# A change to a kernel

A Trainium2 kernel in raw Bass. Each change is traced through the code before it is run; then its result is given, and at the end why.

## The inputs

From the reference program:

~~~python
D_MODEL = 1024
BATCH = 1
SEQ = 256
DEPTH = 2
CONV_CH = D_MODEL // 2
CONV_WIDTH = 31
SB_HEADS = 8
SB_HEAD_DIM = 64
SB_WIDTH = SB_HEADS * SB_HEAD_DIM
Q_BLOCK = 128
EV_IN = 2 * CONV_CH + 3 * SB_WIDTH
EV_OUT_IN = CONV_CH + SB_WIDTH
LRU_WIDTH = D_MODEL
LRU_BLOCKS = 8
LRU_BLOCK_SIZE = LRU_WIDTH // LRU_BLOCKS
LRU_CONV_WIDTH = 4
LRU_C = 8.0
N_GROUPS = 4
EXPERTS_PER_GROUP = 4
N_EXPERTS = N_GROUPS * EXPERTS_PER_GROUP
TOP_K = 2
GROUP_SCORE_K = 2
D_FF_EXPERT = 512
MOE_BLOCK = 128
N_EVEN = (DEPTH + 1) // 2
N_ODD = DEPTH // 2
EPS = 1e-6
GRID_W = 64
CTX_LEN = 256
HEAD_DIM = 64
BLOCK = 128
WINDOW = 128
A_HEADS = 4
A_KV_HEADS = 2
B_HEADS = 4
B_KV_HEADS = 2
C_HEADS = 8
C_Q_RANK = 256
C_KV_RANK = 128
C_NOPE_DIM = 64
C_ROPE_DIM = 32
C_V_DIM = 64
D_MIX = (A_HEADS + B_HEADS) * HEAD_DIM + C_HEADS * C_V_DIM
D_FF = 4 * D_MODEL
ROPE_THETA = 10000.0
NORM_EPS = 1e-6
NEG_INF = -1e30
DEEPNORM_ALPHA = (2 * DEPTH) ** 0.25
DEEPNORM_BETA = (8 * DEPTH) ** -0.25
def setup_inputs(seed=0):
    out = dict(first_inputs(seed))
    for name, value in second_inputs(seed + 1).items():
        if name != "x":
            out[name + "_2"] = value
    return out
def setup_inputs(seed=0):
    import zlib
    import numpy as np
    out = dict(_drawn_inputs(seed))
    spreads = {}
    factors = {'ev_dw_b': 3.266,
     'ev_ln_g': 3.429,
     'ev_ln_b': 5.492,
     'ev_q_g': 2.865,
     'ev_k_g': 4.342,
     'od_conv_b': 2.675,
     'od_rg_b': 8.0,
     'od_ig_b': 4.665,
     'ctx_2': 6.501,
     'c_ctx_2': 2.748,
     'b_mod_2': 7.107,
     'sink_a_2': 64.0,
     'q_norm_b_2': 8.0,
     'k_norm_b_2': 8.0,
     'mla_q_norm_2': 8.0,
     'mla_kv_norm_2': 8.0,
     'w_uq_2': 5.377,
     'w_uk_2': 5.838}
    for name, (base, spread) in spreads.items():
        noise = np.random.default_rng([zlib.crc32(name.encode()), seed]).standard_normal(out[name].shape)
        drawn = base * np.exp(spread * noise) if base else spread * noise
        out[name] = __import__('jax').numpy.asarray(drawn.astype(out[name].dtype))
    for name, factor in factors.items():
        out[name] = (out[name] * factor).astype(out[name].dtype)
    return out
~~~

## The kernel

This version passes the check below. Parts that the changes do not touch are left out, as marked.

~~~python
import math
from contextlib import ExitStack
import numpy as np
import concourse.bass as bass
from concourse import mybir
P = 128
CW = 2048
NSLOT = 8
NCHUNK = 24 * 4 + 14 + 13 + 2 * 96 + 2 * 44
CAP = 128
EPS = 1e-6
ALPHA = 4.0 ** 0.25
# ... lines 13 to 37 left out
    def put(name, a):
        o, w = COFF[name]
        c[:a.shape[0], o:o + a.shape[1]] = a
# ... lines 41 to 96 left out
        assert self.real or key not in self.at
        self.at[key] = (e, self.n[e])
        return self.sem[e]
    def pe(self, *key):
        return self._name("pe", key)
    def dve(self, *key):
        return self._name("dve", key)
    def act(self, *key):
        return self._name("act", key)
    def pool(self, *key):
        return self._name("pool", key)
# ... lines 108 to 111 left out
    def wait_ge(self, eng, *key):
        if self.real:
            self._ge(eng, *self.at[key])
# ... lines 115 to 120 left out
        self.had = {k: v for k, v in self.had.items() if k[0] != id(eng)}
class Rota:
    def __init__(self, banks, before=None):
# ... lines 124 to 131 stand in the diff
ALU, ACT, AX = mybir.AluOpType, mybir.ActivationFunctionType, mybir.AxisListType
MUL, ADD, MAX, MIN, SUB = ALU.mult, ALU.add, ALU.max, ALU.min, ALU.subtract
WORK = 24640
MW = 2560
EXPERT = (("w1", 0), ("w3", 0), ("w1", 1), ("w3", 1), ("w2", 0), ("w2", 1))
def k8(ap, n):
    return ap.rearrange("p (k n) -> p k n", n=n)
def bc(ap, n):
    return ap.unsqueeze(1).broadcast_to([ap.shape[0], n, ap.shape[1]])
def build(nc, d):
    plan, freed = [], []
    with ExitStack() as ctx:
        big = [("HH", 8 * 512), ("work", WORK)] + [(f"ring{i}", CW) for i in range(NSLOT)]
        def sb(name, n):
            return ctx.enter_context(nc.sbuf_tensor(name, [P, n], F32))
        with ExitStack() as first:
            HHt, work, *ring = [first.enter_context(nc.sbuf_tensor(n, [P, w], F32)) for n, w in big]
        halves = {n: ctx.enter_context(nc.sbuf_tensor(n + "_halves", [P, w], R)) for n, w in big}
# ... lines 150 to 157 left out
        bank = [ctx.enter_context(nc.psum_tensor(f"bank{i}", [P, 512], F32)) for i in range(8)]
# ... lines 159 to 162 left out
        s_more = [ctx.enter_context(nc.semaphore(f"s_more{i}")) for i in range(4)]
# ... lines 164 to 168 left out
        HH = k8(HHt[:, :], 512)
# ... lines 170 to 175 left out
        def con_(name, rows=slice(0, P), a=0, b=None):
            o, w = COFF[name]
            return con[rows, o + a:o + (w if b is None else b)]
        ident, ones = con_("ident"), con_("ones")
        def r_(ap):
            return halves[ap.tensor.name][:, ap.offset:ap.offset + ap.shape[1]]
        def area(start):
            at = [start]
            def wk(n):
                at[0] += n
                return work[:, at[0] - n:at[0]]
            return wk, at
        def chunk(st, *key):
            plan.append(key)
            freed.append((st, ("used", key)))
        def ring_of(key):
            return ring[place[key] % NSLOT][:, :]
# ... lines 193 to 195 left out
        def mms(pe, out, pairs):
            for i, (l, r) in enumerate(pairs):
                t = pe.matmul(out, l, r, start=i == 0, stop=i == len(pairs) - 1)
            return t
        def mm3(pe, out, l, r, start, stop):
            pe.matmul(out, l[0], r[0], start=start, stop=False)
            pe.matmul(out, l[0], r[1], start=False, stop=False)
            return pe.matmul(out, l[1], r[0], start=False, stop=stop)
        def bank_of(pe, st, rota, *key):
            b, before = rota.of[key]
            if before is not None and before[0] == "mod":
                st.bg.wait_mod(pe, before[1])
            elif before is not None:
                st.wait_ge(pe, "evicted", before)
            return bank[b]
        class Modulation:
# ... lines 212 to 217 left out
            def plan(self, s):
                g, r = divmod(s, 11)
                if g < 3 and r == 0:
                    chunk(self.st, self.which, self.l, 0, g)
                if g < 3 and 1 <= r < 8:
                    chunk(self.st, self.which, self.l, r, g)
# ... lines 224 to 277 left out
        class Norm:
# ... lines 279 to 300 left out
            def dve(self, dve):
                st, s0, mod = self.st, self.s0, self.M.mod
# ... lines 303 to 324 left out
        class Even:
            def __init__(self, bg):
                self.st, self.bg = stage("even"), bg
                wk, _ = area(MW)
# ... lines 329 to 549 left out
                        dve.scalar_tensor_tensor(out=s, in0=z[:, 0:384], scalar=0.0, in1=self.az[i % 3], op0=MAX, op1=ADD).then_inc(st.dve("evicted", ("z", i)), 1)
# ... lines 551 to 577 left out
        class Out:
# ... lines 579 to 609 left out
            def dve(self, dve):
                st, mod = self.st, self.M.mod
                for j in range(4):
# ... lines 613 to 615 left out
                    st.wait_ge(dve, "used", (self.key, j))
# ... lines 617 to 627 left out
            def wait_ge(self, eng, key):
                self.st.wait_ge(eng, key)
        class Moe:
            def __init__(self, l, bg, M):
# ... lines 632 to 695 stand in the diff
                    loaded(act, key)
# ... lines 697 to 733 stand in the diff
                for i in range(4):
                    self.st.wait_ge(pe, "zero", i)
                for o in range(8):
                    pe.matmul(self.Y[o], yh[:, o, :], r_(pt), start=False, stop=False, skip_group_check=True)
                    t = pe.matmul(self.Y[o], yl[:, o, :], r_(pt), start=False, stop=last, skip_group_check=True)
                t.then_inc(st.pe("scatter", e), 1)
            def pe_turn(self, pe, st, ro, e):
                b = bank_of(pe, st, ro, "turn", e)
                st.wait_ge(pe, "a", e)
# ... lines 743 to 748 stand in the diff
                for t2 in range(2):
                    for k in range(8):
# ... lines 751 to 753 left out
                for i in range(4):
                    a, h = divmod(i, 2)
                    b = bank_of(pe, st, self.ro, "rows", i)
                    for k in range(4):
                        t = pe.transpose(b[:, P * k:P * k + P], H1[:, 4 * h + k, P * a:P * a + P], ident)
                    t.then_inc(st.pe("rows", i), 1)
                bP, mask = bank[5], self.mask
                st.wait_ge(pe, "mask")
                pe.matmul(bP[:, 0:16], con_("strict"), mask[:, 0:16], start=True, stop=True)
# ... lines 763 to 801 stand in the diff
                with pe.Else():
                    self.pe_more(pe)
                self.after_more(pe)
# ... lines 805 to 813 stand in the diff
                            n = 6 * e + 2 * j + i
                            w = k8(self.buf[n % 2], 512)
                            pe.wait_ge(s_more[2 * self.l + n % 2], 16 * (n // 2 + 1))
                            for h in range(2):
                                st.wait_ge(pe, "evicted", ("gather", e, h))
                            for k in range(4):
                                t = pe.matmul(b[:, :], x[:, 4 * j + k, :], w[:, k, :], start=j == k == 0, stop=j == 1 and k == 3)
                            t.then_inc(st.pe("used", n), 1)
                    self.pe_turn(pe, st, ro, e)
                    for j in range(2):
                        n = 6 * e + 4 + j
                        w = k8(self.buf[n % 2], 512)
                        b = bank_of(pe, st, ro, "down", e, j)
                        pe.wait_ge(s_more[2 * self.l + n % 2], 16 * (n // 2 + 1))
                        st.wait_ge(pe, "evicted", ("turn", e))
                        mms(pe, b[:, :], [(a[:, f, :], w[:, f, :]) for f in range(4)]).then_inc(st.pe("used", n), 1)
# ... lines 830 to 840 stand in the diff
                    regs[id(eng)] = [eng.alloc_register(f"n{i}_{len(regs)}") for i in range(4)]
                r = regs[id(eng)]
# ... lines 843 to 847 left out
            def act_spread(self, act, st, ro, e, pt, g):
                b = bank[ro.of["spread", e][0]]
                st.wait_ge(act, "spread", e)
# ... lines 851 to 854 left out
                act.activation(r_(pt), b[:, 0:256], ACT.Copy).then_inc(st.act("PT", e), 1)
                act.activation(g[:, 0:1], b[:, 256:257], ACT.Copy).then_inc(st.act("evicted", ("spread", e)), 1)
            def act_silu(self, act, st, ro, e, used):
                st.wait_ge(act, "used", used)
                if e > 0:
                    st.wait_ge(act, "a", e - 1)
                act.activation(self.sl, bank[ro.of["w1", e][0]][:, :], ACT.Silu).then_inc(st.act("evicted", ("w1", e)), 1)
            def act_y(self, act, st, ro, e, j, used, g):
                c = slice(512 * j, 512 * j + 512)
                st.wait_ge(act, "used", used)
                st.wait_ge(act, "evicted", ("spread", e))
# ... lines 866 to 908 stand in the diff
                with act.Else():
                    self.act_more(act)
# ... lines 911 to 921 stand in the diff
                    self.act_spread(act, st, ro, e, self.PT[0], self.g[0])
                    for n in range(4):
                        load(6 * e + n + 2)
                    self.act_silu(act, st, ro, e, 6 * e + 2)
# ... lines 926 to 950 stand in the diff
                if e > 0:
                    st.wait_ge(dve, "turn", e - 1)
                dve.tensor_tensor(self.ag, self.sl, bank[ro.of["w3", e][0]][:, :], MUL).then_inc(st.dve("a", e), 1)
                st.at["evicted", ("w3", e)] = st.at["a", e]
            def dve_y(self, dve, st, ro, e, j, g):
                c = slice(512 * j, 512 * j + 512)
                st.wait_ge(dve, "yh", e, j)
                dve.scalar_tensor_tensor(out=r_(self.yg[1][:, c]), in0=bank[ro.of["down", e, j][0]][:, :], scalar=g[:, 0:1],
                                         in1=r_(self.yg[0][:, c]).bitcast(F32), op0=MUL, op1=SUB).then_inc(st.dve("evicted", ("down", e, j)), 1)
# ... lines 960 to 970 left out
                dve.tensor_tensor(x2, x2, lt, MUL).then_inc(st.dve(name, "first"), 1)
# ... lines 972 to 978 left out
            def route(self, dve):
# ... lines 980 to 982 left out
                def a2(ap):
                    return ap.rearrange("p (a e) -> p a e", a=2)
                sc, bi, top, sel, gate, mask, pq = self.sc, self.bi, self.top, self.sel, self.gate, self.mask, self.pq
# ... lines 986 to 999 left out
                dve.tensor_reduce(den, a2(sel), AX.X, ADD).then_inc(st.dve("den"), 1)
# ... lines 1001 to 1003 left out
                dve.tensor_tensor(a2(gate), a2(sel), rden.unsqueeze(2).broadcast_to([P, 2, 16]), MUL).then_inc(st.dve("gates"), 1)
                bP = bank[5]
                st.wait_ge(dve, "ranks")
                dve.scalar_tensor_tensor(out=pq, in0=bP[:, 0:32], scalar=1.0, in1=mask, op0=ADD, op1=MUL).then_inc(st.dve("places"), 1)
                dve.tensor_reduce(den[0:1, 0:1], bP[0:1, 32:48], AX.X, MAX).then_inc(st.dve("most"), 1)
                st.wait_ge(dve, "most")
                dve.tensor_copy(cnt[0:1, 0:4], den[0:1, 0:1].broadcast_to([1, 4])).then_inc(st.dve("counts"), 1)
            def dve(self, dve, end):
# ... lines 1012 to 1048 stand in the diff
                with dve.Else():
                    self.dve_more(dve)
                self.after_more(dve)
                self.more.wait_end(dve)
# ... lines 1053 to 1062 stand in the diff
                    self.dve_times(dve, st, ro, e, 6 * e + 3)
                    st.wait_ge(dve, "turn", e)
                    dve.tensor_copy(self.aT[0], bank[ro.of["turn", e][0]][:, :]).then_inc(st.dve("evicted", ("turn", e)), 1)
                    for j in range(2):
                        self.dve_y(dve, st, ro, e, j, self.g[0])
        regs = {}
        class Odd:
            def __init__(self):
                self.st = stage("odd")
                wk, _ = area(MW)
# ... lines 1073 to 1199 left out
        class Mix:
            def __init__(self, l, M, bg):
# ... lines 1202 to 1204 left out
                wk, at = area(0)
# ... lines 1206 to 1219 left out
                order = [("fc1", 0)]
# ... lines 1221 to 1225 left out
                wk, at = area(self.base)
# ... lines 1227 to 1310 left out
            def split_act(self, act, i):
                if i < 6:
                    st = self.st
                    loaded(act, self.win[i])
                    if i >= 3:
                        st.wait_ge(act, "used", self.win[i - 3])
                    act.activation(r_(self.wbuf[i % 3]), ring_of(self.win[i]), ACT.Copy).then_inc(st.act("high", i), 1)
            def split_dve(self, dve, i):
                if i < 6:
                    st = self.st
                    st.wait_ge(dve, "high", i)
                    dve.tensor_tensor(r_(ring_of(self.win[i])), ring_of(self.win[i]), r_(self.wbuf[i % 3]).bitcast(F32), SUB).then_inc(st.dve("low", i), 1)
# ... lines 1323 to 1333 left out
                eng.tensor_tensor(r_(self.X[1][:, c]), self.X[1][:, c], r_(self.X[0][:, c]).bitcast(F32), SUB).then_inc(name("xl", k), 1)
            def pool(self, pool):
                st = self.st
                for k in range(0, 8, 2):
                    self.low_x(pool, st.pool, k)
                st.wait_ge(pool, "rope", "kr")
                st.wait_ge(pool, "proj", "vB")
                pool.tensor_copy(self.rows32(self.kC), bc(self.rows32(self.kr), 8)).then_inc(st.pool("shared keys"), 1)
# ... lines 1342 to 1344 left out
            def pe_proj(self, pe, name, w, m, n):
# ... lines 1346 to 1348 left out
                wh, wl = self.cut_w(w)
                xh, xl = [k8(r_(a), 512) for a in self.X]
# ... lines 1351 to 1360 left out
            def pe_part(self, pe, name, part):
# ... lines 1362 to 1365 left out
                sq, t1, _ = self.scr_of(name)
# ... lines 1367 to 1389 left out
            def pe(self, pe):
# ... lines 1391 to 1424 left out
                for i in range(N + 3):
                    if i < N:
# ... lines 1427 to 1429 left out
                        if h < 8:
                            g, rows = h % 4, slice(64 * (h % 4 // 2), 64 * (h % 4 // 2) + 64)
# ... lines 1432 to 1572 left out
            def dve_h(self, dve):
                st, mod = self.st, self.M.mod
# ... lines 1575 to 1587 left out
            def rope(self, dve, name, q, b):
                st = self.st
                _, t1, t2 = self.scr_of(name)
# ... lines 1591 to 1638 left out
            def dve(self, dve):
                st, l = self.st, self.l
                dve.tensor_scalar(small[:, 0:1], par_(f"qn{l}"), 0.125, None, MUL).then_inc(st.dve("gq"), 1)
                for ev in self.events:
# ... lines 1643 to 1651 left out
                    elif ev[0] == "rot":
                        h, rr = ev[1], slice(64, 96)
                        _, t1, t2 = self.scr_of(("rot", h))
# ... lines 1655 to 1686 left out
                                dve.tensor_copy(s[:, 0:n], b[:, 0:n]).then_inc(st.dve("evicted", ("s", i)), 1)
# ... lines 1688 to 1731 left out
            def feed(self):
                if self.fed < len(self.w):
                    chunk(self.st, *self.w[self.fed])
                    self.fed += 1
# ... lines 1736 to 1761 left out
            def split_dve(self, dve, i):
                if i < len(self.w):
                    st = self.st
                    st.wait_ge(dve, "high", i)
                    dve.tensor_tensor(r_(ring_of(self.w[i])), ring_of(self.w[i]), r_(self.buf[i % 3]).bitcast(F32), SUB).then_inc(st.dve("low", i), 1)
            def weight(self, i, c):
                return [k8(r_(a), c) for a in (self.buf[i % 3], ring_of(self.w[i]))]
# ... lines 1769 to 1981 left out
            def pool(self, pool):
                st, n = self.st, self.n
                for k in range(8):
                    c = slice(512 * k, 512 * k + n)
                    st.wait_ge(pool, "xh", k)
                    pool.tensor_tensor(r_(self.X[1][:, c]), self.X[1][:, c], r_(self.X[0][:, c]).bitcast(F32), SUB).then_inc(st.pool("xl", k), 1)
# ... lines 1988 to 2010 left out
        place = {key: i for i, key in enumerate(plan)}
# ... lines 2012 to 2023 left out
                sp.dma_start(ring[i % NSLOT][:, :], d["ws"][i]).then_inc(slot_sem[i % NSLOT], 16)
# ... lines 2025 to 2114 left out
        for st in stages.values():
# ... lines 2116 to 2133 left out
def lay_out(x, plan):
# ... lines 2135 to 2141 left out
    X = {k: f(v) for k, v in x.items()}
# ... lines 2143 to 2181 left out
    ws = np.zeros((len(plan), P, CW), np.float32)
    for i, key in enumerate(plan):
# ... lines 2184 to 2187 left out
    def put(name, a):
        o, w = POFF[name]
        par[:, o:o + w] = a
# ... lines 2191 to 2233 left out
    plan = build(nc, d)
# ... lines 2235 to 2238 left out
~~~

## The check

Each version is built for the chip and then run in the instruction-level simulator with its race detector on. The run must end, and the outputs must be finite and agree with the reference within bounds. A version can fail by a data race, a semaphore race, a deadlock, NaN or inf, wrong values, a read of memory that it has not written, or a refusal by the build. The simulator fills memory that was never written with NaN and refuses most reads of bytes that still belong to an earlier tile.

## Change 1, to the kernel above

~~~diff
--- before.py
+++ after.py
@@ -124,8 +124,9 @@
         self.banks, self.i, self.of = banks, 0, {}
         self.held = dict(before.held) if before else {}
     def take(self, *key):
-        b = self.banks[self.i % len(self.banks)]
+        self.put(self.banks[self.i % len(self.banks)], *key)
         self.i += 1
+    def put(self, b, *key):
         self.of[key] = (b, self.held.get(b))
         self.held[b] = key
 F32, R = mybir.dt.float32, mybir.dt.float32r
@@ -632,64 +633,74 @@
                 self.l, self.st, self.more, self.bg, self.M = l, stage(f"moe{l}"), stage(f"more{l}"), bg, M
                 self.st.bg = bg
                 wk, at = area(MW)
+                self.rows = [k8(work[:, 0:2048], 1024), HH]
+                self.rowsr = [k8(r_(work[:, 0:2048]), 1024), k8(halves["HH"][:, :], 512)]
+                self.sl = work[:, 2048:2560]
                 self.sc, self.bi, self.top, self.sel, self.gate, self.mask, self.pq = [wk(32) for _ in range(7)]
                 self.c1, self.c2 = wk(128), wk(128)
                 self.gs, self.gsel, self.den, self.rden = wk(8), wk(8), wk(2), wk(2)
-                self.rows = k8(work[:, 0:2048], 1024)
-                self.Pm = [k8(wk(2 * CAP), CAP) for _ in range(2)]
+                self.Pm = [wk(4 * CAP) for _ in range(2)]
                 self.PT = [wk(256) for _ in range(2)]
                 self.g = [wk(2) for _ in range(2)]
-                self.xg = [(wk(1024), wk(1024)) for _ in range(2)]
+                self.xg = [(wk(1024), wk(1024)) for _ in range(3)]
                 self.yg = (wk(1024), wk(1024))
-                self.sl, self.ag, self.aT = wk(512), wk(512), (wk(512), wk(512))
+                self.ag, self.aT = wk(512), (wk(512), wk(512))
                 assert at[0] <= WORK - 5 * CW
                 self.buf = [work[:, WORK - CW * (i + 1):WORK - CW * i] for i in range(5)]
-                self.w = [(n, l, e, j) for e in range(16) for n, j in EXPERT]
                 self.Y = [bank[4 + i // 2][:, 256 * (i % 2):256 * (i % 2) + 256] for i in range(8)]
-                fed = [0]
-                def feed():
-                    if fed[0] < 96:
-                        chunk(self.st, *self.w[fed[0]])
-                        fed[0] += 1
-                for _ in range(4):
-                    feed()
+                self.w, self.first = [], []
+                for e in range(17):
+                    self.first.append(len(self.w))
+                    if e < 16:
+                        self.w += [(n, l, e, j) for n in ("w1", "w3") for j in range(2)]
+                    if e > 0:
+                        self.w += [("w2", l, e - 1, j) for j in range(2)]
+                for e in range(17):
+                    for i, key in enumerate(self.w[self.first[e]:(self.first + [96])[e + 1]]):
+                        chunk(self.st, *key)
+                        if i in (0, 3):
+                            bg.plan(2 * e + (i > 0))
                 ro = self.ro = Rota([2, 3, 0, 1])
                 for i in range(4):
                     ro.take("rows", i)
-                self.plan_ahead(ro, 0)
-                for e in range(16):
-                    bg.plan(2 * e)
-                    self.plan_bg(ro, 2 * e)
-                    ro.take("w1", e)
-                    ro.take("w3", e)
-                    for _ in range(4):
-                        feed()
-                    ro.take("turn", e)
-                    bg.plan(2 * e + 1)
-                    self.plan_bg(ro, 2 * e + 1)
-                    if e < 15:
-                        self.plan_ahead(ro, e + 1)
-                    for j in range(2):
-                        ro.take("down", e, j)
-                        feed()
-                self.plan_bg(ro, 32)
+                for i in range(8):
+                    ro.put(i % 4, "fill", 0, i // 4, i % 4)
+                for e in range(17):
+                    if e < 16:
+                        ro.put(0, "w1", e)
+                    if e > 0:
+                        ro.put(2, "turn", e - 1)
+                    if e < 16:
+                        ro.put(3, "spread", e)
+                    for g in self.flushed(e):
+                        ro.put(3, "mod", g)
+                    if e < 16:
+                        ro.put(1, "w3", e)
+                    n = self.ahead(e)
+                    if n:
+                        ro.put(0, "fill", *n, 0)
+                        ro.put(0, "fill", *n, 1)
+                    if e > 0:
+                        ro.put(2, "down", e - 1, 0)
+                    if n:
+                        ro.put(0, "fill", *n, 2)
+                    if e > 0:
+                        ro.put(3, "down", e - 1, 1)
+                    if n:
+                        ro.put(1, "fill", *n, 3)
                 mo = self.mo = Rota([2, 3, 0, 1])
                 for e in range(16):
-                    self.plan_ahead(mo, e)
+                    mo.take("gather", e, 0)
+                    mo.take("gather", e, 1)
+                    mo.take("spread", e)
                     for key in (("w1", e), ("w3", e), ("turn", e), ("down", e, 0), ("down", e, 1)):
                         mo.take(*key)
-            def plan_ahead(self, ro, e):
-                ro.take("gather", e, 0)
-                ro.take("gather", e, 1)
-                ro.take("spread", e)
-            def plan_bg(self, ro, s):
-                g, r = divmod(s, 11)
-                if r == 10:
-                    ro.take("mod", g)
+            def ahead(self, e):
+                return (e // 2 + 1, e % 2) if e < 14 else None
+            def flushed(self, e):
+                return [s // 11 for s in (2 * e, 2 * e + 1) if s % 11 == 10 and s < 33]
             def mod_bank(self, g):
-                return bank[self.ro.of["mod", g][0]]
-            def cut(self, pair, c):
-                return [k8(r_(a), c) for a in pair]
+                return bank[3][:, 320:352]
             def split_act(self, act, i):
                 if i < 96:
                     st, key = self.st, self.w[i]
@@ -697,37 +708,45 @@
                     if i >= 5:
                         st.wait_ge(act, "used", self.w[i - 5])
                     act.activation(r_(self.buf[i % 5]), ring_of(key), ACT.Copy).then_inc(st.act("high", i), 1)
-            def split_low(self, eng, name, i):
-                st, key = self.st, self.w[i]
-                st.wait_ge(eng, "high", i)
-                eng.tensor_tensor(r_(ring_of(key)), ring_of(key), r_(self.buf[i % 5]).bitcast(F32), SUB).then_inc(name("low", i), 1)
             def split_dve(self, dve, i):
-                if i < 96 and i % 2 == 0:
-                    self.split_low(dve, self.st.dve, i)
+                if i < 96:
+                    st, key = self.st, self.w[i]
+                    st.wait_ge(dve, "high", i)
+                    dve.tensor_tensor(r_(ring_of(key)), ring_of(key), r_(self.buf[i % 5]).bitcast(F32), SUB).then_inc(st.dve("low", i), 1)
             def pool(self, pool):
+                st = self.st
                 for i in range(1, 96, 2):
-                    self.split_low(pool, self.st.pool, i)
+                    key = self.w[i]
+                    st.wait_ge(pool, "high", i)
+                    for q in range(4):
+                        c = slice(512 * q, 512 * q + 512)
+                        w = ring_of(key)[:, c]
+                        t = pool.tensor_tensor(r_(w), w, r_(self.buf[i % 5][:, c]).bitcast(F32), SUB)
+                    t.then_inc(st.pool("low", i), 1)
             def weight(self, i):
                 return [k8(r_(a), 512) for a in (self.buf[i % 5], ring_of(self.w[i]))]
-            def pe_gather(self, pe, st, ro, e, pm, whole=False):
-                rows = self.rows
-                if e == 0 and not whole:
-                    for i in range(4):
-                        st.wait_ge(pe, "evicted", ("rows", i))
-                for h in range(2):
-                    b = bank_of(pe, st, ro, "gather", e, h)
-                    st.wait_ge(pe, "pick", e)
-                    for k in range(4):
-                        o = 4 * h + k
-                        t = mms(pe, b[:, P * k:P * k + P], [(rows[:, a, P * o:P * o + P], pm[:, a, :]) for a in range(2)])
-                    t.then_inc(st.pe("gather", e, h), 1)
+            def row_block(self, views, part, a, o):
+                if part == 0:
+                    return views[0][:, a, P * o:P * o + P]
+                b = 8 * a + o
+                return views[1][:, b // 2, P * (b % 2):P * (b % 2) + P]
+            def pe_fill(self, pe, p, half, i):
+                st = self.st
+                b = bank_of(pe, st, self.ro, "fill", p, half, i)
+                st.wait_ge(pe, "pick", p)
+                pm = k8(r_(self.Pm[p % 2]), 2 * CAP)
+                for k in range(2):
+                    o = 4 * half + 2 * (i % 2) + k
+                    t = mms(pe, b[:, 256 * k:256 * k + 256], [(self.row_block(self.rowsr, i // 2, a, o), pm[:, a, :]) for a in range(2)])
+                t.then_inc(st.pe("fill", p, half, i), 1)
+            def pe_spread(self, pe, st, ro, e, pm):
                 b = bank_of(pe, st, ro, "spread", e)
                 for a in range(2):
-                    pe.transpose(b[:, P * a:P * a + P], pm[:, a, :], ident)
+                    pe.transpose(b[:, P * a:P * a + P], pm[a], ident)
                 self.st.wait_ge(pe, "gates")
-                mms(pe, b[:, 256:257], [(pm[:, a, :], self.gate[:, 16 * a + e:16 * a + e + 1]) for a in range(2)]).then_inc(st.pe("spread", e), 1)
+                mms(pe, b[:, 256:257], [(pm[a], self.gate[:, 16 * a + e:16 * a + e + 1]) for a in range(2)]).then_inc(st.pe("spread", e), 1)
             def pe_scatter(self, pe, st, e, pt, last):
-                yh, yl = self.cut(self.yg, P)
+                yh, yl = [k8(r_(a), P) for a in self.yg]
                 st.wait_ge(pe, "evicted", ("down", e, 0))
                 st.wait_ge(pe, "evicted", ("down", e, 1))
                 st.wait_ge(pe, "PT", e)
@@ -743,6 +762,30 @@
                 for f in range(4):
                     t = pe.transpose(b[:, P * f:P * f + P], self.ag[:, P * f:P * f + P], ident)
                 t.then_inc(st.pe("turn", e), 1)
+            def pe_up(self, pe, e, name, j):
+                st = self.st
+                i = self.first[e] + 2 * (name == "w3") + j
+                b = bank_of(pe, st, self.ro, name, e) if j == 0 else bank[self.ro.of[name, e][0]]
+                xh, xl = [k8(r_(a), 256) for a in self.xg[(2 * (e // 2) + j) % 3]]
+                c = slice(P * (e % 2), P * (e % 2) + P)
+                wh, wl = self.weight(i)
+                st.wait_ge(pe, "low", i)
+                for q in range(4):
+                    st.wait_ge(pe, "evicted", ("fill", e // 2, j, q))
+                for k in range(4):
+                    t = mm3(pe, b[:, :], (xh[:, k, c], xl[:, k, c]), (wh[:, k, :], wl[:, k, :]), j == k == 0, j == 1 and k == 3)
+                t.then_inc(st.pe("used", self.w[i]), 1)
+            def pe_down(self, pe, e, j):
+                st = self.st
+                i = self.first[e + 1] + (4 if e < 15 else 0) + j
+                ah, al = [k8(r_(a), CAP) for a in self.aT]
+                b = bank_of(pe, st, self.ro, "down", e, j)
+                wh, wl = self.weight(i)
+                st.wait_ge(pe, "low", i)
+                st.wait_ge(pe, "evicted", ("turn", e))
+                for f in range(4):
+                    t = mm3(pe, b[:, :], (ah[:, f, :], al[:, f, :]), (wh[:, f, :], wl[:, f, :]), f == 0, f == 3)
+                t.then_inc(st.pe("used", self.w[i]), 1)
             def pe(self, pe, norm):
                 st = self.st
                 rw = k8(par_("rw", 0, 128), 16)
@@ -763,39 +806,41 @@
                 mms(pe, bP[:, 16:32], [(con_("strict"), mask[:, 16:32]), (ones, mask[:, 0:16])])
                 mms(pe, bP[:, 32:48], [(ones, mask[:, 0:16]), (ones, mask[:, 16:32])]).then_inc(st.pe("ranks"), 1)
                 reg = self.load_count(pe)
-                self.pe_gather(pe, st, self.ro, 0, self.Pm[0])
-                for e in range(16):
+                for i in range(4):
+                    st.wait_ge(pe, "evicted", ("rows", i))
+                for i in range(8):
+                    self.pe_fill(pe, 0, i // 4, i % 4)
+                for e in range(17):
+                    n = self.ahead(e)
+                    if e < 16:
+                        self.pe_up(pe, e, "w1", 0)
+                    if e > 0:
+                        self.pe_turn(pe, st, self.ro, e - 1)
+                    if e < 16:
+                        self.pe_up(pe, e, "w1", 1)
+                    if e > 1:
+                        self.pe_scatter(pe, st, e - 2, self.PT[e % 2], False)
+                    if e < 16:
+                        pm = k8(self.Pm[e // 2 % 2], CAP)
+                        self.pe_spread(pe, st, self.ro, e, [pm[:, 2 * a + e % 2, :] for a in range(2)])
                     self.mod_pe(pe, 2 * e)
-                    xh, xl = self.cut(self.xg[e % 2], CAP)
-                    bt = [bank_of(pe, st, self.ro, n, e) for n in ("w1", "w3")]
-                    for j in range(2):
-                        for i, b in enumerate(bt):
-                            n = 6 * e + 2 * j + i
-                            wh, wl = self.weight(n)
-                            st.wait_ge(pe, "low", n)
-                            for h in range(2):
-                                st.wait_ge(pe, "evicted", ("gather", e, h))
-                            for k in range(4):
-                                q = 4 * j + k
-                                t = mm3(pe, b[:, :], (xh[:, q, :], xl[:, q, :]), (wh[:, k, :], wl[:, k, :]), q == 0, q == 7)
-                            t.then_inc(st.pe("used", self.w[n]), 1)
+                    self.mod_pe(pe, 2 * e + 1)
+                    if e < 16:
+                        self.pe_up(pe, e, "w3", 0)
+                    if n:
+                        self.pe_fill(pe, *n, 0)
+                    if e < 16:
+                        self.pe_up(pe, e, "w3", 1)
+                    if n:
+                        self.pe_fill(pe, *n, 1)
                     if e > 0:
-                        self.pe_scatter(pe, st, e - 1, self.PT[(e - 1) % 2], False)
-                    self.pe_turn(pe, st, self.ro, e)
-                    self.mod_pe(pe, 2 * e + 1)
-                    if e < 15:
-                        self.pe_gather(pe, st, self.ro, e + 1, self.Pm[(e + 1) % 2])
-                    ah, al = self.cut(self.aT, CAP)
-                    for j in range(2):
-                        n = 6 * e + 4 + j
-                        b = bank_of(pe, st, self.ro, "down", e, j)
-                        wh, wl = self.weight(n)
-                        st.wait_ge(pe, "low", n)
-                        st.wait_ge(pe, "evicted", ("turn", e))
-                        for f in range(4):
-                            t = mm3(pe, b[:, :], (ah[:, f, :], al[:, f, :]), (wh[:, f, :], wl[:, f, :]), f == 0, f == 3)
-                        t.then_inc(st.pe("used", self.w[n]), 1)
-                self.mod_pe(pe, 32)
+                        self.pe_down(pe, e - 1, 0)
+                    if n:
+                        self.pe_fill(pe, *n, 2)
+                    if e > 0:
+                        self.pe_down(pe, e - 1, 1)
+                    if n:
+                        self.pe_fill(pe, *n, 3)
                 self.pe_scatter(pe, st, 15, self.PT[1], True)
                 with pe.If_lt(reg, CAP + 1):
                     pe.drain().then_inc(self.more.sem["pe"], self.more.end.get("pe", 1))
@@ -805,9 +850,15 @@
             def pe_more(self, pe):
                 st, ro = self.more, self.mo
                 x, a = k8(self.xg[0][0], CAP), k8(self.aT[0], CAP)
-                pm, pt = self.Pm[0], self.PT[0]
+                pm, pt = k8(self.Pm[0], CAP), self.PT[0]
                 for e in range(16):
-                    self.pe_gather(pe, st, ro, e, pm, True)
+                    for h in range(2):
+                        b = bank_of(pe, st, ro, "gather", e, h)
+                        st.wait_ge(pe, "pick", e)
+                        for k in range(4):
+                            t = mms(pe, b[:, P * k:P * k + P], [(self.row_block(self.rows, i, a2, 4 * h + k), pm[:, a2, :]) for i in range(2) for a2 in range(2)])
+                        t.then_inc(st.pe("gather", e, h), 1)
+                    self.pe_spread(pe, st, ro, e, [pm[:, i, :] for i in range(2)])
                     bt = [bank_of(pe, st, ro, n, e) for n in ("w1", "w3")]
                     for j in range(2):
                         for i, b in enumerate(bt):
@@ -830,11 +881,9 @@
                     self.pe_scatter(pe, st, e, pt, e == 15)
             def mod_pe(self, pe, s):
                 g, r = divmod(s, 11)
-                if r == 10:
+                if r == 10 and g < 3:
                     bank_of(pe, self.st, self.ro, "mod", g)
-                self.bg.pe(pe, s, self.mod_bank)
-            def mod_dve(self, dve, s):
-                self.bg.dve(dve, s, self.mod_bank)
+                    self.bg.pe(pe, s, self.mod_bank)
             def load_count(self, eng):
                 self.st.wait_ge(eng, "counts")
                 if id(eng) not in regs:
@@ -866,43 +915,61 @@
                 if e > 0:
                     st.wait_ge(act, "scatter", e - 1)
                 act.activation(r_(self.yg[0][:, c]), bank[ro.of["down", e, j][0]][:, :], ACT.Copy, scale=g[:, 0:1]).then_inc(st.act("yh", e, j), 1)
-            def act_ahead(self, act, e):
-                st = self.st
-                for h in range(2):
-                    c = slice(512 * h, 512 * h + 512)
-                    st.wait_ge(act, "gather", e, h)
-                    if e >= 2:
-                        st.wait_ge(act, "used", self.w[6 * (e - 2) + 3])
-                    act.activation(r_(self.xg[e % 2][0][:, c]), bank[self.ro.of["gather", e, h][0]][:, :], ACT.Copy).then_inc(st.act("xh", e, h), 1)
-                self.act_spread(act, st, self.ro, e, self.PT[e % 2], self.g[e % 2])
+            def fill_to(self, p, half, i):
+                n = 2 * p + half
+                return r_(self.xg[n % 3][i // 2][:, 512 * (i % 2):512 * (i % 2) + 512]), bank[self.ro.of["fill", p, half, i][0]][:, :]
+            def act_fill(self, act, p, half, i):
+                st = self.st
+                to, b = self.fill_to(p, half, i)
+                st.wait_ge(act, "fill", p, half, i)
+                act.activation(to, b, ACT.Copy).then_inc(st.act("evicted", ("fill", p, half, i)), 1)
             def act(self, act):
                 st, ro = self.st, self.ro
                 for i in range(4):
                     self.split_act(act, i)
                 st.wait_ge(act, "logits")
                 act.activation(self.sc, bank[4][:, 0:32], ACT.Sigmoid).then_inc(st.act("scores"), 1)
-                for i in (1, 3):
+                for i in range(4):
+                    a, h = divmod(i, 2)
                     st.wait_ge(act, "rows", i)
-                    act.activation(self.rows[:, i // 2, 512:1024], bank[ro.of["rows", i][0]][:, :], ACT.Copy).then_inc(st.act("evicted", ("rows", i)), 1)
+                    act.activation(self.rowsr[0][:, a, 512 * h:512 * h + 512], bank[ro.of["rows", i][0]][:, :], ACT.Copy).then_inc(st.act("rows high", i), 1)
+                self.split_act(act, 4)
                 reg = self.load_count(act)
-                self.act_ahead(act, 0)
-                n = 4
-                for e in range(16):
-                    self.split_act(act, n)
-                    self.split_act(act, n + 1)
-                    self.act_silu(act, st, ro, e, self.w[6 * e + 2])
-                    self.split_act(act, n + 2)
-                    self.split_act(act, n + 3)
-                    st.wait_ge(act, "turn", e)
+                for i in range(0, 8, 2):
+                    self.act_fill(act, 0, i // 4, i % 4)
+                for e in range(17):
+                    n, i = self.ahead(e), self.first[e]
+                    if e < 16:
+                        self.split_act(act, i + 5)
                     if e > 0:
-                        st.wait_ge(act, "used", self.w[6 * e - 1])
-                    act.activation(r_(self.aT[0]), bank[ro.of["turn", e][0]][:, :], ACT.Copy).then_inc(st.act("ah", e), 1)
-                    if e < 15:
-                        self.act_ahead(act, e + 1)
-                    for j in range(2):
-                        self.act_y(act, st, ro, e, j, self.w[6 * e + 4 + j], self.g[e % 2])
-                        self.split_act(act, n + 4 + j)
-                    n += 6
+                        st.wait_ge(act, "turn", e - 1)
+                        if e > 1:
+                            st.wait_ge(act, "used", ("w2", self.l, e - 2, 1))
+                        act.activation(r_(self.aT[0]), bank[ro.of["turn", e - 1][0]][:, :], ACT.Copy).then_inc(st.act("ah", e - 1), 1)
+                    if e < 16:
+                        self.act_silu(act, st, ro, e, ("w1", self.l, e, 1))
+                        self.split_act(act, i + 6)
+                        self.act_spread(act, st, self.ro, e, self.PT[e % 2], self.g[e % 2])
+                    if n:
+                        self.act_fill(act, *n, 0)
+                    if e < 16:
+                        self.split_act(act, i + 7)
+                    if n:
+                        self.act_fill(act, *n, 1)
+                    if e < 16:
+                        self.split_act(act, i + 8)
+                    if e > 0:
+                        self.act_y(act, st, ro, e - 1, 0, ("w2", self.l, e - 1, 0), self.g[(e - 1) % 2])
+                    if n:
+                        self.act_fill(act, *n, 2)
+                    if 0 < e < 16:
+                        self.split_act(act, i + 9)
+                    if e > 0:
+                        self.act_y(act, st, ro, e - 1, 1, ("w2", self.l, e - 1, 1), self.g[(e - 1) % 2])
+                    if n:
+                        self.act_fill(act, *n, 3)
+                    if 0 < e < 16:
+                        self.split_act(act, i + 10)
                 st.wait_ge(act, "scatter", 15)
                 with act.If_lt(reg, CAP + 1):
                     act.drain().then_inc(self.more.sem["act"], self.more.end.get("act", 1))
@@ -911,11 +978,12 @@
                 self.after_more(act)
             def act_more(self, act):
                 st, ro = self.more, self.mo
+                order = [(n, self.l, e, j) for e in range(16) for n, j in EXPERT]
                 def load(n):
                     if n < 96:
                         if n >= 2:
                             st.wait_ge(act, "used", n - 2)
-                        act.dma_start(self.buf[n % 2], d["ws"][place[self.w[n]]]).then_inc(s_more[2 * self.l + n % 2], 16)
+                        act.dma_start(self.buf[n % 2], d["ws"][place[order[n]]]).then_inc(s_more[2 * self.l + n % 2], 16)
                 load(0)
                 load(1)
                 for e in range(16):
@@ -926,25 +994,16 @@
                     for j in range(2):
                         self.act_y(act, st, ro, e, j, 6 * e + 4 + j, self.g[0])
                         load(6 * e + 6 + j)
-            def pick(self, dve, st, e, r, pm):
-                io = con_("iota", a=CAP * r, b=CAP * r + CAP)
-                if st is self.st and e >= 2:
-                    st.wait_ge(dve, "spread", e - 2)
-                if st is self.more and e > 0:
-                    st.wait_ge(dve, "spread", e - 1)
+            def pick(self, dve, p):
+                st = self.st
+                if p >= 2:
+                    st.wait_ge(dve, "spread", 2 * p - 3)
+                pm = self.Pm[p % 2]
+                io = con_("iota", b=CAP).unsqueeze(1).broadcast_to([P, 2, CAP])
                 for a in range(2):
-                    i = 16 * a + e
-                    t = dve.tensor_scalar(pm[:, a, :], io, self.pq[:, i:i + 1], None, ALU.is_equal)
-                    if a == 1:
-                        t.then_inc(st.dve("pick", e), 1)
-            def dve_ahead(self, dve, e):
-                st = self.st
-                for h in range(2):
-                    c = slice(512 * h, 512 * h + 512)
-                    st.wait_ge(dve, "xh", e, h)
-                    xh, xl = self.xg[e % 2]
-                    dve.tensor_tensor(r_(xl[:, c]), bank[self.ro.of["gather", e, h][0]][:, :], r_(xh[:, c]).bitcast(F32),
-                                      SUB).then_inc(st.dve("evicted", ("gather", e, h)), 1)
+                    q = self.pq[:, 16 * a + 2 * p:16 * a + 2 * p + 2].unsqueeze(2).broadcast_to([P, 2, CAP])
+                    t = dve.tensor_tensor(k8(r_(pm[:, 256 * a:256 * a + 256]), CAP), io, q, ALU.is_equal)
+                t.then_inc(st.dve("pick", p), 1)
             def dve_times(self, dve, st, ro, e, used):
                 st.wait_ge(dve, "evicted", ("w1", e))
                 st.wait_ge(dve, "used", used)
@@ -1012,37 +1071,47 @@
                 st, ro = self.st, self.ro
                 self.split_dve(dve, 0)
                 self.split_dve(dve, 2)
-                for i in (0, 2):
-                    st.wait_ge(dve, "rows", i)
-                    dve.tensor_copy(self.rows[:, i // 2, 0:512], bank[ro.of["rows", i][0]][:, :]).then_inc(st.dve("evicted", ("rows", i)), 1)
                 self.route(dve)
                 reg = self.load_count(dve)
-                self.pick(dve, st, 0, 0, self.Pm[0])
-                self.dve_ahead(dve, 0)
+                self.pick(dve, 0)
+                st.wait_ge(dve, "rows", 3)
+                for i in range(4):
+                    a, h = divmod(i, 2)
+                    b = 4 * a + 2 * h
+                    st.wait_ge(dve, "rows high", i)
+                    dve.tensor_tensor(self.rowsr[1][:, b:b + 2, 0:256], k8(bank[ro.of["rows", i][0]][:, :], 256),
+                                      k8(self.rows[0][:, a, 512 * h:512 * h + 512], 256), SUB).then_inc(st.dve("evicted", ("rows", i)), 1)
                 st.wait_ge(dve, "places")
                 for i in range(4):
                     dve.memset(bank[4 + i][:, :], 0.0).then_inc(st.dve("zero", i), 1)
-                n = 4
-                for e in range(16):
+                for i in range(1, 8, 2):
+                    to, b = self.fill_to(0, i // 4, i % 4)
+                    st.wait_ge(dve, "fill", 0, i // 4, i % 4)
+                    dve.tensor_copy(to, b).then_inc(st.dve("evicted", ("fill", 0, i // 4, i % 4)), 1)
+                self.split_dve(dve, 4)
+                for e in range(17):
+                    i = self.first[e]
+                    if e > 1:
+                        self.dve_y(dve, st, ro, e - 2, 1, self.g[e % 2])
+                        self.split_dve(dve, i + 4 if e < 16 else 96)
                     self.mod_dve(dve, 2 * e)
-                    if e < 15:
-                        self.pick(dve, st, e + 1, 0, self.Pm[(e + 1) % 2])
-                    self.split_dve(dve, n)
-                    self.split_dve(dve, n + 1)
-                    self.dve_times(dve, st, ro, e, self.w[6 * e + 3])
-                    self.split_dve(dve, n + 2)
-                    self.split_dve(dve, n + 3)
-                    st.wait_ge(dve, "ah", e)
-                    dve.tensor_tensor(r_(self.aT[1]), bank[ro.of["turn", e][0]][:, :], r_(self.aT[0]).bitcast(F32),
-                                      SUB).then_inc(st.dve("evicted", ("turn", e)), 1)
+                    if e > 0:
+                        st.wait_ge(dve, "ah", e - 1)
+                        dve.tensor_tensor(r_(self.aT[1]), bank[ro.of["turn", e - 1][0]][:, :], r_(self.aT[0]).bitcast(F32),
+                                          SUB).then_inc(st.dve("evicted", ("turn", e - 1)), 1)
+                    if e < 14 and e % 2 == 0:
+                        self.pick(dve, e // 2 + 1)
+                    if e < 16:
+                        self.split_dve(dve, i + 6)
                     self.mod_dve(dve, 2 * e + 1)
-                    if e < 15:
-                        self.dve_ahead(dve, e + 1)
-                    for j in range(2):
-                        self.dve_y(dve, st, ro, e, j, self.g[e % 2])
-                        self.split_dve(dve, n + 4 + j)
-                    n += 6
-                self.mod_dve(dve, 32)
+                    for g in self.flushed(e):
+                        self.bg.dve(dve, 11 * g + 10, self.mod_bank)
+                    if e < 16:
+                        self.dve_times(dve, st, ro, e, ("w3", self.l, e, 1))
+                        self.split_dve(dve, i + 8)
+                    if e > 0:
+                        self.dve_y(dve, st, ro, e - 1, 0, self.g[(e - 1) % 2])
+                self.dve_y(dve, st, ro, 15, 1, self.g[1])
                 st.wait_ge(dve, "scatter", 15)
                 with dve.If_lt(reg, CAP + 1):
                     dve.drain().then_inc(self.more.sem["dve"], self.more.end.get("dve", 1))
@@ -1053,10 +1122,19 @@
                 for o in range(8):
                     dve.scalar_tensor_tensor(out=X1[:, o, :], in0=self.Y[o], scalar=self.M.mod[:, 40 + o, 0:1], in1=X1[:, o, :],
                                              op0=MUL, op1=ADD).then_inc(st.dve("x", o), 1)
+            def mod_dve(self, dve, s):
+                if s % 11 != 10:
+                    self.bg.dve(dve, s)
             def dve_more(self, dve):
                 st, ro = self.more, self.mo
+                pm = k8(self.Pm[0], CAP)
                 for e in range(16):
-                    self.pick(dve, st, e, 1, self.Pm[0])
+                    if e > 0:
+                        st.wait_ge(dve, "spread", e - 1)
+                    for a in range(2):
+                        i = 16 * a + e
+                        t = dve.tensor_scalar(pm[:, a, :], con_("iota", a=CAP, b=2 * CAP), self.pq[:, i:i + 1], None, ALU.is_equal)
+                    t.then_inc(st.dve("pick", e), 1)
                     for h in range(2):
                         st.wait_ge(dve, "gather", e, h)
                         dve.tensor_copy(self.xg[0][0][:, 512 * h:512 * h + 512], bank[ro.of["gather", e, h][0]][:, :]).then_inc(st.dve("evicted", ("gather", e, h)), 1)
~~~

### Trace

1. The diff, in order.
 - `Rota.put` chooses a bank explicitly; `take` calls it.
 - `Moe.__init__`: rows become high (`work[:, 0:2048]`) and low (`HH`); `sl` moves to `work[:, 2048:2560]`; `Pm` is 2×512, `xg` has 3 pairs; weight order, ring plan and bank plan are new.
 - `mod_bank` becomes `bank[3][:, 320:352]`.
 - The low halves: DVE one instruction, Pool four pieces.
 - `pe_fill`, `pe_spread`, `pe_up`, `pe_down` replace gather and the inline loops; scatter runs two behind.
 - ACT, DVE and the `more` branch follow; `pick` serves two experts.

2. Does the space fit? Columns: 2560 + 224 + 256 + 20 = 3060; `Pm` 1024 gives 4084; `PT` 512 and `g` 4 give 4600; `xg` 6144 gives 10744; `yg` 2048 gives 12792; `ag` 512 and `aT` 1024 give 14328. The assertion allows 24640 − 10240 = 14400. It holds.

3. Is every weight split once? `first` = 0, 4, 10, 16, ..., 88, 94. ACT splits 0–4, then e=0: 5–8; e=1: 9–14; e=2: 15–20; e=15 (i=88): 93, 94, 95. DVE takes 0, 2, 4; e=0: 6, 8; e=1: 10, 12; e=2: 14, 16, 18; e=15: 92, 94. Pool takes the odd ones. `pe_down(15, j)` uses 94 + j and `pe_down(0, j)` uses 4 + 4 + j = 8, 9, both `w2`. All 96 are covered.

4. Does Pool's single increment cover four pieces? Each is on all partitions with its own columns. The Trainium skill's GPSIMD page says a core starts the next instruction after finishing its own share, and completion needs all eight cores. The last completion therefore covers the first three. No piece reads another's output, so the warning about other cores' partitions does not bite.

5. Banks. For a middle e with fills, PE order is w1 (0), turn (2), spread (3), mod (3), w3 (1), fill 0 and 1 (0), down 0 (2), fill 2 (0), down 1 (3), fill 3 (1). The `put` order is identical. Fill 0 waits for silu's eviction, fill 1 for fill 0, fill 3 for `("w3", e)`, and spread e for `("down", e-2, 1)`. The eight opening fills use banks 0–3 twice, first behind rows. At e=16: turn 15 (2), mod 2 (3), down 0 (2), down 1 (3). No bank is rewritten before its reader ends.

6. Are the fill shapes and indices right? `o = 4*half + 2*(i%2) + k` lands at bank columns 256k, then at `512*(i%2)` of part `i//2`. `pe_up` reads `xh[:, k, c]` with stride 256 and `c = P*(e%2)`. Column 256(2(i%2)+k) is the same block. `Pm` is [a][expert][CAP]: fill takes 256 columns per a, spread takes `2*a + e%2`. Both agree. Each fill accumulates two matmuls per 256-column piece, one group at a time, in one 2 KiB bank.

7. Are three `xg` pairs enough? Number n = 2p+half replaces n−3. For p=1, half 1, n=3 overwrites n=0, which experts 0 and 1 read at j=0. At e=1, PE issues `pe_up(1,"w3",0)` before fill 0, and ACT waits `"fill"`. The skill's TensorE page says matmuls complete in program order. For half 0, n−3 is (p−2, 1), last read in the previous iteration. Closed.

8. Could `pick` overwrite a live `Pm`? Pick p is issued at e=2p−2 and waits spread 2p−3, the last use of that slot; its fills were earlier at e=2p−6 and 2p−5. The last pick is p=7 at e=12. The broadcast operands are both [P,2,128] and start at partition 0.

9. Rows. ACT writes `rowsr[0]` and increments `"rows high"`; DVE waits for it, then subtracts from the same bank, so the two never share it in time. Row block b = 8a+o is read at `b//2`, columns 128(b%2); DVE writes rows 4a+2h and the next, columns 0:256. For a=1, h=1 these are rows 6 and 7, matching b=12..15. The DVE write waits `"rows", 3`, after PE's transposes of H1. Whatever part of `HH` H1 names, those reads are over. The exact aliases are left out.

10. Could `sl` at 2048:2560 meet another user? `Even` and `Odd` also start at MW, so something uses 0:2560. The old `rows` already took 0:2048 with the background work running; the last 512 columns cannot be settled since the lines are left out. Within Moe, ACT waits `"a", e-1` before rewriting `sl`.

11. `PT` and `g`: act_spread e writes slot e%2 after PE's spread e, which follows scatter e−2 and waits for eviction of down (e−2, 1), the last DVE read of `g`. `aT[0]` waits used w2 of e−2; `ag` waits turn e−1; `yg[0]` waits scatter e−1, and DVE's `yg[1]` follows `"yh"`.

12. Deadlock. With background chunks active an expert takes eight ring places, so w[i+10] needs w[i+4] used. ACT splits it last in iteration e, after `act_y(e-1, 1)`. Split i+7 needs bg(2e) released; DVE does that before turn. Low i+4 is made by DVE at the start of e, low i+5 by Pool after ACT's first split. DVE `dve_times` needs w3's lows, i+2 from the previous iteration and i+3 from Pool. Opening: places w0 b0 w1 w2 w3 b1 w4 b2, then w5 needs w0 used. Every wait points backwards.

13. Modulation steps. For e=5, DVE runs `mod_dve(11)` before the flush of step 10, where formerly 10 came first. Could step 11 overwrite what PE's step 10 reads? The body of `Modulation.dve` is left out, so whether its r=0 step waits for PE or writes other storage is not visible. Steps 21 and 22 keep their order. At e=16 `mod_dve(33)` is new; `plan` guards `g < 3`, and whether `dve` does is left out. The flush of 32 still runs. The 32 mod columns lie beyond the spread's 257 and, at e=5 and e=10, wait for its eviction.

14. The overflow branch: `pe_more` sums high and low rows through `row_block`, four matmuls per block. `order` rebuilds the old key list, so `act.dma_start` sources match n = 6e+.... `dve_more` waits spread e−1 before rewriting `Pm[0]`. Consistent.

15. Weighing. No printed line gives a certain fault. The riskiest visible new access is the refill of `xg[0]` at e=1, closed by ACT's wait on `"fill"` after `pe_up(1,"w3",0)`. The remaining doubt is step 11 ahead of the flush of step 10, a data race if the accumulator is shared without its own wait, and next the call with 33. The forecast is a pass, with a race as the main alternative.

Verdict before the run: it passes the check (chance of passing: 63 in 100).

### Result

The version read memory that it had not written, or went out of bounds.

~~~text
RuntimeError: Attempt to read data for sbuf tensor work (id: 7) accessed memory that's potentially conflicting with
  - work_halves (line 150, 
~~~

## Trying a fix

The message says that a read through the tensor `work` met bytes held by its alias `work_halves`; its text is cut after "line 150". In Moe, ACT writes the high rows through `self.rowsr[0]`, a view of `work_halves`, and DVE's low-row subtraction then reads them through `self.rows[0]`, which change 1 makes a plain view of `work`. The printed code elsewhere reads such data as `r_(...).bitcast(F32)`, so the reader must use the writer's tensor. Defining `self.rows` from the halves mends the subtraction and also both parts read in `pe_more`, where `HH` has the same slip. A second printed place is `Pm`: `pick` writes it through `r_`, but `pe` hands `pe_spread` a `work` view. `pe_more` stays as it is, since `dve_more` writes `Pm[0]` through `work`.

~~~diff
--- before.py
+++ after.py
@@ -634,5 +634,5 @@
                 self.st.bg = bg
                 wk, at = area(MW)
-                self.rows = [k8(work[:, 0:2048], 1024), HH]
+                self.rows = [k8(r_(work[:, 0:2048]).bitcast(F32), 1024), k8(halves["HH"][:, :].bitcast(F32), 512)]
                 self.rowsr = [k8(r_(work[:, 0:2048]), 1024), k8(halves["HH"][:, :], 512)]
                 self.sl = work[:, 2048:2560]
@@ -822,5 +822,5 @@
                         self.pe_scatter(pe, st, e - 2, self.PT[e % 2], False)
                     if e < 16:
-                        pm = k8(self.Pm[e // 2 % 2], CAP)
+                        pm = k8(r_(self.Pm[e // 2 % 2]).bitcast(F32), CAP)
                         self.pe_spread(pe, st, self.ro, e, [pm[:, 2 * a + e % 2, :] for a in range(2)])
                     self.mod_pe(pe, 2 * e)
~~~

The patched reads name the same columns and the same fp32 bits, but through the tensor that wrote them, so the refusal should go for the rows and for `Pm`. No space, count or wait changes. The new risk is small: a bitcast view in a rearrange. The larger risk is a second fault that the first one hid, such as the modulation step 11 ahead of the flush of step 10, or a left-out user of `work[:, 2048:2560]`. Chance of passing: 77 in 100.

The patched version deadlocked.

~~~text
DeadlockException: Deadlock detected!
simulate(): machine quiescent with 65 timeline(s) still parked — deadlock:
  core 0 I-142: parked on SemWait { wait: SyncWait { sync_type: semaphore, id: 124, ant_name: Some("s_mod1_dve"), wait_mode: sem_ge_imm, wait_value: Some(1), wait_reg: None }, receive_overhead_ns: 0 }
  core 0 I-1462: parked on DeviceAcquire { device: Engine { engine: PE, component: WAIT_STAGE }, role: OTHER, parts: DeviceParts { mask: 65535, mode: 0 } }
  core 0 I-1462: parked on SemWait { wait: SyncWait { sync_type: semaphore, id: 153, ant_name: Some("s_moe0_act"), wait_mode: sem_ge_imm, wait_value: Some(20), wait_reg: None }, receive_overhead_ns: 29 }
  core 0 I-1463: parked on DeviceAcquire { device: Engine { engine: PE, component: WAIT_STAGE }, role: OTHER, parts: DeviceParts { mask: 65535, mode: 0 } }
[cut]
~~~

### A second try, on top of the first

The refused read is gone; a deadlock that it hid now shows. The message is cut after I-1463. ACT's count 20 on `s_moe0_act` is `act_fill(1,0,0)`, awaited by PE's fill 1 at e=0. PE has passed `"pick", 1`, so DVE has passed `mod_dve(0)`, yet `s_mod1_dve` has not reached 1. The ring order is w0 b0 w1 w2 w3 b1 w4 b2 w5 w6, so w6 takes b0's slot. I-142 is likely the load queue waiting for b0, which a step after 0, likely step 1, releases. ACT stops at split 6 and DVE at `split_dve(6)`, ahead of `mod_dve(1)`. The new ring plan and order set this off. Split 14 at e=2 repeats it: b5 precedes w14 and needs b3, released by step 4. Both modulation steps must precede the splits behind them; this keeps the plan.

~~~diff
--- before.py
+++ after.py
@@ -1094,6 +1094,7 @@
                     if e > 1:
                         self.dve_y(dve, st, ro, e - 2, 1, self.g[e % 2])
+                    self.mod_dve(dve, 2 * e)
+                    if e > 1:
                         self.split_dve(dve, i + 4 if e < 16 else 96)
-                    self.mod_dve(dve, 2 * e)
                     if e > 0:
                         st.wait_ge(dve, "ah", e - 1)
@@ -1102,7 +1103,7 @@
                     if e < 14 and e % 2 == 0:
                         self.pick(dve, e // 2 + 1)
+                    self.mod_dve(dve, 2 * e + 1)
                     if e < 16:
                         self.split_dve(dve, i + 6)
-                    self.mod_dve(dve, 2 * e + 1)
                     for g in self.flushed(e):
                         self.bg.dve(dve, 11 * g + 10, self.mod_bank)
~~~

With step 1 ahead of `split_dve(6)`, b0 is released, w6 loads, and ACT goes on to count 20. Step 2e ahead of split i+4 frees b3, b5 and their like before w14 and w20 are needed; a count through all three groups finds no later cycle if each chunk is released one step on. The splits and steps touch separate data. A release two steps on would still deadlock, and step 11 ahead of the flush of step 10 remains a doubt. Chance of passing: 68 in 100.

The patched version passed the check.

The pass confirms that the refused reads and the deadlock are gone (the patched version was not run on a chip). The patch cures the fault that had stopped the first try and keeps the plan of change 1; it only lets modulation steps run before the splits of i+4 and i+6. Neither move was tested alone. That b0 is released at step 1 and b3 at step 4 was a guess at left-out lines of `Modulation`.

## Why change 1 failed

Two rules decide the case.

The first: bytes with two tensor names are, in most reads, to be read under the name that last wrote them, or the simulator refuses the read. The printed kernel keeps it with `r_(...).bitcast(F32)`. Before the change `self.rows` and `Pm` were written and read under plain `work`, which protected them. The Trainium skill's SBUF page says an operand is one start address with steps and counts. With the overlay at equal addresses and the semaphores ordering writer and reader, a chip would read the intended bytes. Only the checker objects to this first fault, so the first try quiets the check and leaves the bytes read the same.

The second: in a ring loaded in order, an engine must not wait for a chunk, directly or through another engine, while its own work that must come before the release of the slot of that chunk, or of one ahead of it, still stands behind that wait. The old plan put b0 behind w3, and its slot was wanted again only by b2, the modulation chunk that the plan placed at the start of the next expert. The new plan puts it behind w0 and wants the slot for w6, split within e=0. This is a cycle of waits, not a matter of names.

The trace in hindsight. Step 9 went wrong. It closed "ACT writes `rowsr[0]` and increments `"rows high"`; DVE waits for it, then subtracts" on order and bank use, without quoting the operand `self.rows[0]`. It assumed that two names for one address are interchangeable.

Step 6 matched the columns of `Pm` ("Both agree") and missed the same split of names. Step 14 called the overflow branch "Consistent" although `row_block(self.rows, ...)` reads plain `work` and `HH` after writes through `rowsr`.

Step 12 missed the deadlock. Its opening count stopped at "then w5 needs w0 used", one place short of w6, which takes the slot of b0. Its general count named only `w[i+4]` for `w[i+10]`. It left out that the chunk of step 2e+3 can stand ahead of `w[i+10]` and take the slot of step 2e+1's chunk, as b5 takes b3's ahead of w14. It also took for granted that each modulation step releases its own chunk, and concluded "Every wait points backwards". Step 15 was therefore false in saying "No printed line gives a certain fault": the reads alone were one.

The counts in steps 2, 3, 7 and 8 hold on recount. The doubt in step 13, `mod_dve(11)` ahead of the flush of step 10, did not trip the patched version, where the call still precedes the flush.

To carry over. When a change starts writing a buffer through an overlaid tensor name, such as `r_`, list every reader of those bytes and check that each one, up to the next write under another name, uses that name, with a bitcast where it needs the other dtype. When it reorders a shared ring, follow each reused slot to the instruction that releases it, and check that nothing this instruction depends on, the earlier instructions of its own engine included, waits for the new chunk or for one loaded behind it.
